# A change to a kernel

A Trainium2 kernel in raw Bass. Each change is traced through the code before it is run; then its result is given, and at the end why.

## The inputs

From the reference program:

~~~python
D_MODEL = 1024
BATCH = 1
SEQ = 1024
DEPTH = 2
N_MEM = 256
D_MAIN = D_MODEL
N_POOL_GROUPS = 4
POOL_WINDOWS = (2, 4, 8, 16)
POOL_GROUP = D_MAIN // N_POOL_GROUPS
FOX_HEADS = 16
FOX_HEAD_DIM = D_MAIN // FOX_HEADS
MEM_HEADS = 4
MEM_HEAD_DIM = 128
D_MEM = MEM_HEADS * MEM_HEAD_DIM
D_MIX = D_MAIN + D_MEM
D_IN = 2 * D_MIX
N_A = DEPTH // 2
N_B = DEPTH - N_A
Q_BLOCK = 128
ALPHA = (2 * DEPTH) ** 0.25
BETA = (8 * DEPTH) ** -0.25
LN_EPS = 1e-5
DEPTH_2 = 1
MIX_WIDTH = D_MODEL
GMLP_WIDTH = MIX_WIDTH // 2
RWKV_WIDTH = MIX_WIDTH - GMLP_WIDTH
HEAD_DIM = 64
GMLP_HEADS = GMLP_WIDTH // HEAD_DIM
RWKV_HEADS = RWKV_WIDTH // HEAD_DIM
CHUNK = 128
DECAY_LORA = 32
ICLR_LORA = 32
GATE_LORA = 96
RWKV_PROJ = 3 * RWKV_WIDTH + DECAY_LORA + ICLR_LORA + GATE_LORA
IN_WIDTH = 2 * GMLP_WIDTH + RWKV_PROJ
N_GROUPS = 4
EXPERTS_PER_GROUP = 8
N_EXPERTS = N_GROUPS * EXPERTS_PER_GROUP
TOP_K = 2
EXPERT_HIDDEN = 512
MOE_BLOCK = 128
RMS_EPS = 1e-6
GN_EPS = 64e-5
def setup_inputs(seed=0):
    out = dict(first_inputs(seed))
    for name, value in second_inputs(seed + 1).items():
        if name != "x":
            out[name + "_2"] = value
    return out
def setup_inputs(seed=0):
    import zlib
    import numpy as np
    out = dict(_drawn_inputs(seed))
    spreads = {}
    factors = {'mem': 2.888,
     'w_mem_kv': 2.747,
     'pool_scale': 3.359,
     'ada_b_2': 4.137,
     'norm1_g_2': 3.245,
     'gmlp_ln_w_2': 8.0,
     'gmlp_ln_b_2': 8.0,
     'gmlp_bs_2': 3.234,
     'rwkv_w2_2': 8.0,
     'rwkv_k_k_2': 21.809,
     'rwkv_k_a_2': 4.827,
     'rwkv_gn_w_2': 8.0,
     'rwkv_gn_b_2': 39.903,
     'norm2_g_2': 3.248,
     'router_group_b_2': 8.0,
     'router_expert_b_2': 25.15}
    for name, (base, spread) in spreads.items():
        noise = np.random.default_rng([zlib.crc32(name.encode()), seed]).standard_normal(out[name].shape)
        drawn = base * np.exp(spread * noise) if base else spread * noise
        out[name] = __import__('jax').numpy.asarray(drawn.astype(out[name].dtype))
    for name, factor in factors.items():
        out[name] = (out[name] * factor).astype(out[name].dtype)
    return out
~~~

## The kernel

This version passes the check below. Parts that the changes do not touch are left out, as marked.

~~~python
import math
from contextlib import ExitStack
import concourse.bass as bass
from concourse import mybir
F32 = mybir.dt.float32
F32R = mybir.dt.float32r
BF16 = mybir.dt.bfloat16
I32 = mybir.dt.int32
U32 = mybir.dt.uint32
ALU = mybir.AluOpType
ACT = mybir.ActivationFunctionType
X = mybir.AxisListType.X
P = 128
D = 1024
S = 1024
NT = S // P
ND = D // P
HALF = 512
NH = S // HALF
# ... lines 20 to 27 left out
MEM_SCALE = 128.0 ** -0.5
# ... lines 29 to 37 left out
        self.banks, self.full, self.free = banks, full, free
        self.n, self.at = 0, {}
    def take(self, key):
        self.at[key] = self.n
        self.n += 1
        before = self.n - len(self.banks)
        return self.banks[self.at[key] % len(self.banks)], (before if before > 0 else None)
    def next(self):
        before = self.n + 1 - len(self.banks)
        return self.banks[self.n % len(self.banks)], (before if before > 0 else None)
    def nth(self, key):
        return self.at[key] + 1
    def bank(self, key):
        return self.banks[self.at[key] % len(self.banks)]
class Chain:
    def __init__(self, sem):
        self.sem, self.n = sem, 0
# ... lines 55 to 62 left out
    def sem(self, name):
        if self.of_stage is None:
            return self.ctx.enter_context(self.nc.semaphore(name))
        self.of_stage.append(self.nc.alloc_semaphore(name=name))
        return self.of_stage[-1]
# ... lines 68 to 79 left out
    bank, free = ring.next()
# ... lines 81 to 85 left out
        self.nc, self.E = nc, E
# ... lines 87 to 91 left out
        E = self.E
# ... lines 93 to 97 left out
        self.nc, self.E, self.used = nc, E, used
# ... lines 99 to 117 left out
        E, cols = self.E, slice(hf * HALF, (hf + 1) * HALF)
# ... lines 119 to 209 left out
def stage_memory_kv(nc, E, A):
    with ExitStack() as st:
        halves, landed = E.kv_w, E.kv_landed
# ... lines 213 to 257 left out
class MemoryAttention:
    def __init__(self, nc, E, layer, ringA, ringD, st):
        self.nc, self.E, self.ringA, self.ringD = nc, E, ringA, ringD
# ... lines 261 to 264 left out
        self.bias = E.sb("mem_bias" + n, [P, NT], ctx=st)
# ... lines 266 to 293 left out
        for hf in range(NH):
# ... lines 295 to 320 left out
        for hf in range(NH):
# ... lines 322 to 324 left out
    def exps(self, act, h):
        nc, ring = self.nc, self.ringA
        for tp in range(NT // 2):
# ... lines 328 to 330 left out
            for j in range(2):
                t = 2 * tp + j
                last = nc.scalar.activation(self.probs[:, t, :], ring.bank(("s", h, tp))[:, j * N_MEM:(j + 1) * N_MEM], ACT.Exp,
                                            bias=self.bias[:, t:t + 1], scale=MEM_SCALE, accum_out=self.total[:, t:t + 1])
# ... lines 335 to 352 left out
        ringA = Ring(E.banks[0:4], E.sem("l0A_full"), E.sem("l0A_free"))
        ringD = Ring(E.banks[4:8], E.sem("l0D_full"), E.sem("l0D_free"))
# ... lines 355 to 486 left out
class NormTurn:
    def __init__(self, nc, E, name, ring, st, rows_set, to, scale, shift):
        self.nc, self.E, self.ring, self.rows_set, self.to, self.scale, self.shift = nc, E, ring, rows_set, to, scale, shift
        self.rows = [E.sb(f"{name}_rows{i}", [P, D], ctx=st) for i in range(2)]
        self.ssq, self.dev, self.inv = (E.sb(f"{name}_{x}", [P, 2], ctx=st) for x in ("ssq", "dev", "inv"))
        self.sq_set, self.dev_set, self.xn_set = (E.sem(f"{name}_{x}") for x in ("sq_set", "dev_set", "xn_set"))
        self.stored = None
# ... lines 494 to 517 left out
    def evacuate(self, act, t, halves=(0, 1)):
        nc, ring = self.nc, self.ring
        for h in halves:
            act.wait_ge(ring.full, ring.nth(("t", t, h)))
            for k in range(4):
                c = 4 * h + k
                last = nc.scalar.activation(self.to[:, c, t * P:(t + 1) * P], ring.bank(("t", t, h))[:, k * P:(k + 1) * P], ACT.Identity,
                                            bias=self.shift[:, c:c + 1], scale=self.scale[:, c:c + 1])
            last.then_inc(ring.free, 1)
def stage_out(nc, E, A, layer, rows_in, rows_out, modulate=False, whole=NY):
    n = f"{layer}"
    with ExitStack() as st:
# ... lines 530 to 541 left out
        shift = E.sb("ln_shift" + n, [P, D], ctx=st)
# ... lines 543 to 546 left out
        NX = 2 if SPLIT else 3
        xs = [E.sb(f"x_tile{n}_{i}", [P, D], ctx=st) for i in range(NX)]
        x_landed = [E.sem(f"x_tile_landed{n}_{i}") for i in range(NX)]
        stored = [E.sem(f"x_stored{n}_{i}") for i in range(NX)]
        ln_landed, x_hi_set, whole_used = E.sem("ln_landed" + n), E.sem("out_x_hi_set" + n), E.sem("whole_used" + n)
        var_set, dev_set, rows_set = E.sem("var_set" + n), E.sem("dev_set" + n), E.sem("rows_set" + n)
        ringD = Ring(E.banks[0:4], E.sem("outD_full" + n), E.sem("outD_free" + n))
        ringA = Ring(E.banks[4:8], E.sem("outA_full" + n), E.sem("outA_free" + n))
        norm = NormTurn(nc, E, "n1", ringA, st, rows_set, E.xT, E.mod[:, ND:2 * ND], E.mod[:, 0:ND]) if modulate else None
        with nc.Block() as block:
            @block.tensor
            def _(pe):
# ... lines 559 to 569 left out
                for t in range(NT):
                    banks = []
# ... lines 572 to 702 left out
class Forget:
    def __init__(self, nc, E, A, ring, room, st):
        self.nc, self.E, self.A, self.ring = nc, E, A, ring
# ... lines 706 to 709 left out
        self.landed, self.stored = E.sem("wf_landed"), E.sem("cum_stored")
# ... lines 711 to 724 left out
        nc, E = self.nc, self.E
        pe.wait_ge(self.set["split"], 1)
        for hf in range(NH):
# ... lines 728 to 734 left out
    def softplus(self, act):
        nc, e, of = self.nc, self.e, self.set
# ... lines 737 to 741 left out
        nc.scalar.activation(e, e, ACT.Ln, bias=self.E.ones[0:FOX_HEADS, 0:1]).then_inc(of["log"], 1)
    def biased(self, dve, link):
        V, ring, of = self.nc.vector, self.ring, self.set
        link(dve, V.memset(self.one, 1.0))
        for hf in range(NH):
# ... lines 747 to 751 left out
    def sums(self, dve, link):
        V, of = self.nc.vector, self.set
# ... lines 754 to 757 left out
def stage_fox(nc, E, A):
# ... lines 759 to 761 left out
    with ExitStack() as st:
# ... lines 763 to 774 left out
        top, bias, total, inv = (E.sb("fox_" + x, [P, 2], ctx=st) for x in ("top", "bias", "total", "inv"))
# ... lines 776 to 1066 left out
        ringA = Ring(E.banks[0:4], E.sem("mA_full"), E.sem("mA_free"))
        ringD = Ring(E.banks[4:8], E.sem("mD_full"), E.sem("mD_free"))
# ... lines 1069 to 1249 left out
RW = 512
HD = 64
NPAIR = RW // P
C = 64
NC = S // C
LORA, GATE_LORA = 32, 96
DECAY = math.exp(-0.5)
LEVELS = 5
UNITS = 4
# ... lines 1259 to 1266 left out
        self.nc, self.E, self.A, self.ring = nc, E, A, ring
# ... lines 1268 to 1273 left out
        self.rows = [E.sb(f"gate_rows{i}", [P, HALF], ctx=st) for i in range(2)]
        self.small, self.stored = E.sem("ada_small"), E.sem("gates_stored")
# ... lines 1276 to 1279 left out
        for to, src in ((self.c_cols[:], A["c_2_cols"]), (self.b[:], A["ada_b_2_cols"]),
                        (gain[:, 0:ND], A["norm1_g_2_cols"]), (gain[:, ND:2 * ND], A["norm2_g_2_cols"])):
# ... lines 1282 to 1284 left out
        for hf in range(2):
# ... lines 1286 to 1294 left out
        for hf in range(2):
# ... lines 1296 to 1302 left out
        V, to = self.nc.vector, self.sum[g % self.SUMS][:]
# ... lines 1304 to 1321 left out
        nc, E, part = self.nc, self.E, self.sum[g % self.SUMS]
        bank, free = self.ring.take(("ada", g))
# ... lines 1324 to 1331 left out
    def take(self, dve, link, g):
        V, E, ring = self.nc.vector, self.E, self.ring
        dve.wait_ge(ring.full, ring.nth(("ada", g)))
        bank = ring.bank(("ada", g))
        if g in self.GATES:
            i, hf = self.GATES.index(g) // 2, g % 2
            dve.wait_ge(self.b_landed[hf], 16 * (i + 1))
            link(dve, V.tensor_tensor(self.rows[hf][:], bank[:], self.rows[hf][:], ALU.add))
            dve.sem_inc(ring.free, 1)
            dve.sem_inc(self.rows_set, 1)
        else:
            V.tensor_tensor(E.mod[:, 4 * g:4 * g + 4], bank[:, 0:4], self.b[:, 4 * g:4 * g + 4], ALU.add).then_inc(ring.free, 1)
    def gains(self, dve, link):
        V, E, ring = self.nc.vector, self.E, self.ring
# ... lines 1346 to 1349 left out
def stage_rwkv_pairs(nc, E, A):
    with ExitStack() as st:
# ... lines 1352 to 1357 left out
        cols = E.sb("rwkv_cols", [P, 12 + 4 * 6], ctx=st)
        mu, w0c, a0c, kkc, kac, rkc = (cols[:, 0:12], *(cols[:, 12 + 4 * i:16 + 4 * i] for i in range(5)))
# ... lines 1360 to 1363 left out
        of_w, of_a = slice(0, LORA), slice(LORA, 2 * LORA)
# ... lines 1365 to 1367 left out
        lw, cl, e2, tmp = (E.sb(x, [P, S], ctx=st) for x in ("lw", "cl", "e2", "tmp"))
        headsel = E.sb("headsel", [P, 2], ctx=st)
        m_up = E.sb("m_up", [P, C], ctx=st)
        m_upeq = E.sb("m_upeq", [P, C], ctx=st)
        m_low0 = E.sb("m_low0", [P, C], ctx=st)
        m_level = E.sb("m_level", [P, LEVELS + 1, C], ctx=st)
        full = E.sb("m_full", [P, P], ctx=st)
        masks_set = E.sem("masks_set")
        r = [E.sb(f"r{i}", [P, S], ctx=st) for i in range(2)]
        k, v, at, bt, rate = (E.sb(x, [P, S], ctx=st) for x in ("k", "v", "at", "bt", "rate"))
        ctr = E.sb("ctr", [P, NC], ctx=st)
        tok = {x: E.sb("tok_" + x, [P, NT, P], ctx=st) for x in "bkv"}
        W = NT * C
        abT, akT, rbT, rkT, Xm, XT, T1 = (E.sb(x, [P, 2, W], ctx=st) for x in ("abT", "akT", "rbT", "rkT", "Xm", "XT", "LX"))
        L = E.sb("L", [P, LEVELS, 2, W], ctx=st)
        aAV, GH = (E.sb(x, [P, 2, NT, 2 * HD], ctx=st) for x in ("aAV", "GH"))
        flat = lambda m: L[:, m - 1, :, :].rearrange("p j n -> p (j n)")
        MTs, Ns, QTs = flat(2), flat(3), flat(4)
        Yi = flat(5).rearrange("p (t n) -> p t n", t=NT)
        ringA = Ring(E.banks[0:4], E.sem("rwA_full"), E.sem("rwA_free"))
        ringD = Ring(E.banks[4:8], E.sem("rwD_full"), E.sem("rwD_free"))
        w_uv = E.sb("w_uv", [P, ND, UVW], ctx=st)
# ... lines 1390 to 1396 stand in the diff
        fill = {("small", 0): 1, ("first", 0): 3}
        for c in range(NPAIR):
            fill |= {("X", c): 1, ("ak", c): 1, ("GH", c): 1, ("N", c): 1}
            if c > 0:
                fill |= {("level", c, 3): 1, ("level", c, 4): 1}
                fill |= {("Yi", c): 2} if c == NPAIR - 1 else {("rk", c): 1, ("level", c, 2): 1}
        units = [(q, t) for q in range(2 * GW // UVW) for t in range(NT)]
        assert sum(fill.values()) == len(units)
        script = [("lora",)]
        front = [("proj", "r"), ("proj", "k"), ("proj", "v"), ("small",), ("sums",)]
        first_front = front[0:2] + front[3:5] + front[2:3]
# ... lines 1408 to 1412 left out
        for c in range(NPAIR):
# ... lines 1414 to 1416 left out
            for m in range(1, LEVELS + 1):
                script.append(("level", c, m))
                script.append(("fill", "level", c, m))
                if c + 1 < NPAIR:
                    f = front[m - 1]
                    script.append((f[0], c + 1, *f[1:]))
# ... lines 1423 to 1428 stand in the diff
                def take(ring, key):
                    bank, free = ring.take(key)
                    wait(pe, ring.free, free)
                    return bank
                def lora():
                    pe.wait_ge(E.w_lora_landed, 16)
                    for i, (lo, n) in enumerate(LORAS):
                        for hf in range(NH):
                            bank = take(ringA, ("lora", i, hf))
# ... lines 1438 to 1441 left out
                def proj(c, kind):
                    m = 3 * c + KIND.index(kind)
                    pe.wait_ge(w_landed[m % NW], 16 * (m // NW + 1))
                    for hf in range(NH):
# ... lines 1446 to 1448 left out
                                                    start=(d == 0), stop=(d == ND - 1))
                        last.then_inc(ringA.full, 1)
                def small_(c):
# ... lines 1452 to 1460 stand in the diff
                    if c == 0:
                        pe.wait_ge(masks_set, E.n_masks)
                    pe.wait_ge(S_["sq"], c + 1)
                    for hf in range(NH):
                        bank = take(ringA, ("n", c, hf))
                        nc.tensor.matmul(bank[:], blocksum[:], tmp[:, hf * HALF:(hf + 1) * HALF], start=True, stop=True).then_inc(ringA.full, 1)
                def turn(c):
                    for x, src in (("v", v), ("k", k), ("b", bt), ("a", at)):
                        if x == "v":
                            pe.wait_ge(S_["shift"], 3 * c + 3)
                        if x == "k":
                            pe.wait_ge(S_["front"], c + 1)
                        for hf in range(NH):
# ... lines 1474 to 1493 left out
                def a_part(c):
                    aT, bT, kT, rT = at, bt, k, r[c % 2]
                    for name, left, right in (("ab", bT, aT), ("X", aT, bT), ("ak", kT, aT), ("rb", bT, rT), ("rk", kT, rT)):
                        banks = [take(ringD, (name, c, j)) for j in range(2)]
                        for t, rows in chunks:
# ... lines 1499 to 1505 stand in the diff
                def level(c, m):
                    for j in range(2):
                        pe.wait_ge(S_["level"], 2 * (LEVELS * c + m - 1) + j + 1)
# ... lines 1509 to 1526 stand in the diff
                    for j in range(2):
                        bank = take(ringA, ("AV", c, j))
                        pe.wait_ge(ringD.free, ringD.nth(("ak", c, j)))
                        for t, rows in chunks:
                            last = nc.tensor.matmul(bank[rows, of(t)], akT[rows, j, of(t)], tok["v"][rows, t, j * HD:(j + 1) * HD], start=True, stop=True)
                        last.then_inc(ringA.full, 1)
                def tail(c):
                    for j in range(2):
                        pe.wait_ge(ringA.free, ringA.nth(("AV", c, j)))
                        pe.wait_ge(ringD.free, ringD.nth(("dXT", c, LEVELS, j)))
                        if j == 1:
                            fill_("GH", c)
                        for th in range(2):
                            bank = take(ringA, ("GH", c, j, th))
                            for t, rows in chunks[8 * th:8 * th + 8]:
                                u = t % UNITS
# ... lines 1543 to 1580 stand in the diff
                         "fill": fill_}
                for name, *args in script:
                    steps[name](*args)
                keep_warm(nc, E, pe, ringA, 10)
            @block.sync
            def _(sp):
                n = 0
                for to, src in ((wa2[of_w, :], A["rwkv_w2_2"][0]), (wa2[of_a, :], A["rwkv_a2_2"][0]),
                                (mu, A["mu_main_cols"]), (mu_x[0][of_w, :], A["mu_w_col"]), (mu_x[0][of_a, :], A["mu_a_col"]), (mu_x[1][:], A["mu_g_col"]),
                                (w0c, A["rwkv_w0_2_cols"]), (a0c, A["rwkv_a0_2_cols"]), (kkc, A["rwkv_k_k_2_cols"]),
# ... lines 1591 to 1664 left out
            def _(pool):
# ... lines 1666 to 1691 left out
                for m in range(0, LEVELS + 1):
# ... lines 1693 to 1698 left out
                    diagonal(m_level[:, m, :])
                done(nc.gpsimd.memset(restart[:], 1.0))
                keep(restart[:].rearrange("p (b n) -> p b n", n=C), [[0, NC], [1, C]], ALU.is_gt, 0, 0)
                done(nc.gpsimd.memset(headsel[:], 1.0))
                keep(headsel[:, 0:1], [[0, 1]], ALU.is_ge, HD - 1, -1)
                keep(headsel[:, 1:2], [[0, 1]], ALU.is_ge, -HD, 1)
                pool.sem_inc(masks_set, E.n_masks)
                for c in range(NPAIR):
# ... lines 1707 to 1713 stand in the diff
                                    pool.wait_ge(S_["stored"], 64 * c)
                            nc.gpsimd.tensor_tensor(L[:, m - 1, j, :].rearrange("p (t n) -> p t n", t=NT), abT[:, j, :].rearrange("p (t n) -> p t n", t=NT),
                                                    m_level[:, m:m + 1, :].broadcast_to([P, NT, C]), ALU.mult).then_inc(S_["level"], 1)
            @block.scalar
            def _(act):
# ... lines 1719 to 1721 left out
                def lora():
                    for i, (_, n) in enumerate(LORAS):
                        for hf in range(NH):
                            bank = got(("lora", i, hf))
                            if i > 0 and hf == 0:
                                act.wait_ge(S_["lora"], i)
                            nc.scalar.copy(z[0:n, 1 + hf * HALF:1 + (hf + 1) * HALF], bank[0:n, :]).then_inc(ringA.free, 1)
                    act.wait_ge(S_["lora"], 1)
                    nc.scalar.activation(xwa[of_w, :], xwa[of_w, :], ACT.Tanh).then_inc(S_["tanh"], 1)
                    act.wait_ge(S_["lora"], 2)
                    nc.scalar.activation(E.xg[:], E.xg[:], ACT.Sigmoid)
                def proj(c, kind):
                    m = 3 * c + KIND.index(kind)
                    for hf in range(NH):
                        bank = got((kind, c, hf))
                        if hf == 0 and m > 0:
# ... lines 1738 to 1745 stand in the diff
                                    act.wait_ge(S_["front"], c)
                                else:
                                    act.wait_ge(ringA.full, ringA.nth(("bonus", c - 1)))
                            nc.scalar.activation(to[:, hf * HALF:(hf + 1) * HALF], bank[:], ACT.Sigmoid, bias=bias[:, c:c + 1]).then_inc(ringA.free, 1)
                    act.wait_ge(S_["shift"], 3 * c + 2)
                    if c > 0:
                        act.wait_ge(S_["front"], c)
                    nc.scalar.activation(tmp[:], k[:], ACT.Square, scale=kkc[:, c:c + 1]).then_inc(S_["sq"], 1)
                def sums(c):
                    for hf in range(NH):
# ... lines 1756 to 1759 left out
                    act.wait_ge(S_["cc"], c + 1)
                    nc.scalar.activation(e2[:], cl[:], ACT.Exp, scale=-1.0).then_inc(S_["exp1"], 1)
                    nc.scalar.activation(cl[:], cl[:], ACT.Exp).then_inc(S_["exp2"], 1)
                    nc.scalar.activation(E.carry[:, c, :], E.carry[:, c, :], ACT.Exp)
                    nc.scalar.activation(lw[:], lw[:], ACT.Exp).then_inc(S_["exp3"], 1)
                def turn(c):
                    for x in "vkba":
                        for hf in range(NH):
                            bank = got(("t" + x, c, hf))
                            if x == "v" and hf == 0 and c > 0:
                                act.wait_ge(S_["rstore"], 16 * c)
                            if x == "a":
                                if hf == 0 and c > 0:
                                    act.wait_ge(ringA.full, ringA.nth(("GH", c - 1, 1, 1)))
                                to = aAV[:, :, 4 * hf:4 * hf + 4, 0:HD].rearrange("p j t n -> p t j n")
                                nc.scalar.copy(to, bank.rearrange("p (t j n) -> p t j n", t=4, j=2)).then_inc(ringA.free, 1)
                            else:
                                nc.scalar.copy(tok[x][:, 4 * hf:4 * hf + 4, :], bank.rearrange("p (t n) -> p t n", t=4)).then_inc(ringA.free, 1)
                    bank = got(("bonus", c))
                    nc.scalar.copy(E.bonus[:, :, 2 * c:2 * c + 2], bank[:, 0:2 * NT].rearrange("p (t j) -> p t j", t=NT)).then_inc(ringA.free, 1)
                turns = iter(units)
                def fill_(*at_):
                    for _ in range(fill.get(at_, 0)):
                        q, t = next(turns)
                        n = q * NT + t
                        bank = got(("uv", q, t))
                        if n >= 2:
# ... lines 1787 to 1792 stand in the diff
                    for j in range(2):
                        bank = got(("AV", c, j))
                        nc.scalar.copy(aAV[:, j, :, HD:2 * HD], bank.rearrange("p (t n) -> p t n", t=NT)).then_inc(ringA.free, 1)
                def level(c, m):
                    for j in range(2):
                        bank = got(("T1", c, m, j))
                        if not (c == 0 and m == 1):
                            before = (c, m - 1) if m > 1 else (c - 1, LEVELS)
                            act.wait_ge(ringD.full, ringD.nth(("dXT", before[0], before[1], j)))
                        nc.scalar.copy(T1[:, j, :], bank[:]).then_inc(ringA.free, 1)
                def tail(c):
                    for j in range(2):
                        if j == 1:
                            fill_("GH", c)
                        for th in range(2):
                            bank = got(("GH", c, j, th))
                            nc.scalar.copy(GH[:, j, 4 * th:4 * th + 4, :], bank.rearrange("p (t n) -> p t n", t=4)).then_inc(ringA.free, 1)
# ... lines 1810 to 1819 left out
            def _(dve):
# ... lines 1821 to 1825 left out
                def lora():
# ... lines 1827 to 1855 left out
                    V.tensor_tensor(lw[:], cl[:], lw[:], ALU.subtract).then_inc(S_["cc"], 1)
                def sums(c):
# ... lines 1858 to 1869 left out
                    link(dve, V.scalar_tensor_tensor(rate[:], R[:], rkc[:, c:c + 1], K[:], ALU.mult, ALU.mult))
                    dve.wait_ge(S_["exp1"], c + 1)
# ... lines 1872 to 1875 left out
                    dve.wait_ge(S_["exp2"], c + 1)
                    link(dve, V.tensor_tensor(R[:], R[:], cl[:], ALU.mult))
                    dve.wait_ge(S_["exp3"], c + 1)
                    V.scalar_tensor_tensor(at[:], at[:], -1.0, lw[:], ALU.mult, ALU.mult).then_inc(S_["front"], 1)
                def turn(c):
                    pass
                def av(c):
                    pass
                def a_part(c):
# ... lines 1885 to 1906 stand in the diff
                        if m < LEVELS:
                            key = ("dX", c, m, j)
                            dve.wait_ge(ringD.full, ringD.nth(key))
                            V.tensor_tensor(Xm[:, j, :], Xm[:, j, :], ringD.bank(key)[:], ALU.add).then_inc(ringD.free, 1)
                        key = ("dXT", c, m, j)
                        dve.wait_ge(ringD.full, ringD.nth(key))
                        V.tensor_tensor(XT[:, j, :], XT[:, j, :], ringD.bank(key)[:], ALU.add).then_inc(ringD.free, 1)
                chunk = lambda to, q: to.rearrange("p (t q n) -> p t q n", q=2, n=HD)[:, :, q, :]
                u3 = lambda x: x.rearrange("p (t n) -> p t n", n=HD)
                def states(c):
                    V = nc.vector
                    for q in range(2):
                        dve.wait_ge(ringD.full, ringD.nth(("MT", c, q)))
                        V.tensor_tensor(chunk(MTs, q), u3(ringD.bank(("MT", c, q))),
                                        E.ident2[:].rearrange("p (o n) -> p o n", o=1).broadcast_to([P, NT, HD]), ALU.add).then_inc(ringD.free, 1)
                    for q in range(2):
                        dve.wait_ge(ringD.full, ringD.nth(("N", c, q)))
                        V.tensor_copy(chunk(Ns, q), u3(ringD.bank(("N", c, q)))).then_inc(ringD.free, 1)
# ... lines 1925 to 1930 left out
                        V.tensor_tensor(chunk(QTs, q), u3(ringD.bank(("Q", c, q))), chunk(r[c % 2][:], q), ALU.add).then_inc(ringD.free, 1)
# ... lines 1932 to 1950 left out
def stage_mix(nc, E, A, rows_in, rows_out, normed_out, y_slots):
# ... lines 1952 to 1954 left out
    with ExitStack() as st:
# ... lines 1956 to 1972 left out
        sq = sb("gn_sq", [P, RW])
        yT_hi, yT_lo = ([sb(f"y2T_{x}{i}", [P, ND, P], F32R) for i in range(2)] for x in ("hi", "lo"))
        NX = 2
# ... lines 1976 to 1990 left out
        ringA = Ring(E.banks[0:2], E.sem("mixA_full"), E.sem("mixA_free"))
        ringO = Ring(E.banks[2:4], E.sem("mixO_full"), E.sem("mixO_free"))
        ringD = Ring(E.banks[4:8], E.sem("mixD_full"), E.sem("mixD_free"))
# ... lines 1994 to 1999 left out
        norm.stored = n_stored
        with nc.Block() as block:
            @block.tensor
            def _(pe):
                def take(ring, key):
                    bank, free = ring.take(key)
                    wait(pe, ring.free, free)
                    return bank
                def chain(c):
# ... lines 2009 to 2015 left out
                    for p in range(NPAIR):
# ... lines 2017 to 2024 left out
                    for h in range(H):
                        last = nc.tensor.matmul(bank[:, h * HD:(h + 1) * HD], wsT[:, h, :], vn[t % 2][:, h * HD:(h + 1) * HD], start=True, stop=True)
                    last.then_inc(ringD.full, 1)
# ... lines 2028 to 2042 stand in the diff
                    pe.wait_ge(sems["ya"], t + 1)
                    pe.wait_ge(sems["yb"], t + 1)
                    for h in range(2):
# ... lines 2046 to 2077 left out
                head = {0: 4, 1: 0, 2: 6}
# ... lines 2079 to 2142 left out
                    sp.wait_ge(sems["rows"], t + 1)
# ... lines 2144 to 2223 left out
                        nc.scalar.activation(sq[:], y[(t - 1) % 2][:, GW:D], ACT.Square).then_inc(sems["sq"], 1)
# ... lines 2225 to 2235 left out
            def _(dve):
# ... lines 2237 to 2239 left out
                heads = lambda ap: ap.rearrange("p (h n) -> p h n", n=HD)
# ... lines 2241 to 2284 left out
                def rwkv_rows(t):
# ... lines 2286 to 2288 left out
                    for j in range(2):
                        head = lambda ap: ap.rearrange("p (c j n) -> p c j n", j=2, n=HD)[:, :, j, :]
# ... lines 2291 to 2299 left out
                    dve.wait_ge(sems["sq"], t + 1)
# ... lines 2301 to 2332 left out
                        ins.then_inc(sems["rows"], 1)
# ... lines 2334 to 2380 left out
def stage_experts(nc, E, A, normed, x_rows, y_slots):
    NR = N_GROUPS + EXPERTS
    with ExitStack() as st:
# ... lines 2384 to 2390 left out
        both = sb("both", [P, NT, EXPERTS], F32R)
# ... lines 2392 to 2395 left out
        before = sb("before", [P, P])
# ... lines 2397 to 2428 left out
        scale, shift = E.mod_rows[:, ND:2 * ND], E.mod_rows[:, 0:ND]
# ... lines 2430 to 2435 left out
        def chunks(ap, x):
# ... lines 2437 to 2525 left out
                    sp.sem_inc(O["through"], 1)
# ... lines 2527 to 2770 left out
                V.tensor_tensor(both[:], one32a[:], one32b[:], ALU.add).then_inc(R["both"], 1)
# ... lines 2772 to 2887 left out
def stage_combine(nc, E, A, y_slots):
    with ExitStack() as st:
# ... lines 2890 to 2893 left out
        sq = sb("c_sq", [P, D])
# ... lines 2895 to 2898 left out
        with nc.Block() as block:
# ... lines 2900 to 2912 left out
            def _(pe):
                right = slice(HALF, D)
# ... lines 2915 to 2943 left out
            def _(dve):
# ... lines 2945 to 2950 left out
                for t in range(NT + 1):
                    if t < NT:
                        left = x[t][:, 0:HALF]
# ... lines 2954 to 2965 left out
def build_program(nc, A):
    with ExitStack() as ctx:
        E = Env(nc, ctx)
        E.psum = ctx.enter_context(nc.psum_tensor("psum", [P, 8 * HALF], F32))
        E.banks = [E.psum[:, i * HALF:(i + 1) * HALF] for i in range(8)]
        E.dve_chain = E.sem("dve_chain")
        E.chain_n = 0
        E.kv_landed = [E.sem(f"mkv_landed{i}") for i in range(2)]
        E.out_stored = E.sem("out_stored")
        E.w0_landed = [E.sem(f"w0_first_landed{i}") for i in range(2)]
        E.wo_first_landed = [E.sem(f"wo_first_landed{i}") for i in range(2)]
        E.wo1_landed = [E.sem(f"wo1_ahead_landed{i}") for i in range(6)]
        E.w_lora_landed = E.sem("w_lora_ahead_landed")
        E.cx_landed = [E.sem(f"cx_landed{t}") for t in range(NT)]
        E.gain_landed = E.sem("final_gain_landed")
        E.mix_ahead = {x: E.sem("mix_ahead_" + x) for x in ("o", "ws", "ln", "small")}
        E.w1_landed = [E.sem(f"w1_landed{i}") for i in range(2)]
        E.ncum_rows = nc.dram_tensor("ncum_rows", (FOX_HEADS, S), F32, kind="Internal").ap()
# ... lines 2984 to 2989 left out
        E.ident = E.sb("ident", [P, P])
        E.ones = E.sb("ones", [P, P])
        E.eps_ln = E.sb("eps_ln", [P, 1])
        E.eps_rms = E.sb("eps_rms", [P, 1])
        E.eps_gn = E.sb("eps_gn", [P, 1])
        E.mod = E.sb("mod", [P, 6 * ND])
        E.mod_rows = E.sb("mod_rows", [P, 2 * ND])
        E.mod_dram = nc.dram_tensor("mod_by_row", (2, D), F32, kind="Internal").ap()
        E.causal = E.sb("causal", [P, P])
        E.icount = E.sb("icount", [P, len(POOL_WINDOWS), PAD])
        E.pool_scale = E.sb("pool_scale", [P, ND])
        E.b_forget = E.sb("b_forget_col", [FOX_HEADS, 1])
        E.gates = nc.dram_tensor("gate_rows_dram", (P, 2 * D), F32, kind="Internal").ap()
# ... lines 3003 to 3007 left out
        halves = lambda name, st: [E.sb(name + n, [P, ND, S], F32R, ctx=st) for n in ("_hi", "_lo")]
# ... lines 3009 to 3101 left out
~~~

## The check

Each version is built for the chip and then run in the instruction-level simulator with its race detector on. The run must end, and the outputs must be finite and agree with the reference within bounds. A version can fail by a data race, a semaphore race, a deadlock, NaN or inf, wrong values, a read of memory that it has not written, or a refusal by the build. The simulator fills memory that was never written with NaN and refuses most reads of bytes that still belong to an earlier tile.

## Change 1, to the kernel above

~~~diff
--- before.py
+++ after.py
@@ -1390,7 +1390,7 @@
         uv_rows = [E.sb(f"uv_rows{i}", [P, UVW], ctx=st) for i in range(2)]
         router_landed = E.sem("router_landed")
         uv_landed, uv_stored = E.sem("w_uv_landed"), [E.sem(f"uv_stored{i}") for i in range(2)]
-        S_ = {x: E.sem("rw_" + x) for x in ("shift", "sq", "cc", "front", "level", "exp1", "exp2", "exp3", "lora", "stored", "tanh", "rstore")}
+        S_ = {x: E.sem("rw_" + x) for x in ("shift", "sq", "cc", "front", "level", "exp1", "exp2", "exp3", "lora", "stored", "tanh", "rstore", "ab")}
         w_in = A["w_in_2"][0].rearrange("(c p) n -> p c n", p=P)
         win = w_in[:, :, 2 * GW:]
         KIND = "rkv"
@@ -1423,6 +1423,7 @@
             script.append(("tail", c))
         chunks = [(t, slice(q * C, (q + 1) * C)) for t in range(NT) for q in range(2)]
         of = lambda t: slice(t * C, (t + 1) * C)
+        other = lambda rows: slice(C - rows.start, P - rows.start)
         with nc.Block() as block:
             @block.tensor
             def _(pe):
@@ -1452,9 +1453,9 @@
                     pe.wait_ge(S_["lora"], 1)
                     pe.wait_ge(S_["tanh"], 1)
                     pe.wait_ge(small, 16 * E.n_small)
-                    for name, rows in (("w", of_w), ("a", of_a)):
-                        for hf in range(NH):
-                            bank = take(ringA, (name, c, hf))
+                    for hf in range(NH):
+                        banks = [take(ringA, (name, c, hf)) for name in "wa"]
+                        for bank, rows in zip(banks, (of_w, of_a)):
                             nc.tensor.matmul(bank[:], wa2[rows, c * P:(c + 1) * P], xwa[rows, hf * HALF:(hf + 1) * HALF],
                                              start=True, stop=True).then_inc(ringA.full, 1)
                 def sums(c):
@@ -1499,7 +1500,8 @@
                             of_chunk = slice(t * P + rows.start, t * P + rows.stop)
                             for j in range(2):
                                 head = slice(j * HD, (j + 1) * HD)
-                                last = nc.tensor.matmul(banks[j][rows, of(t)], left[head, of_chunk], right[head, of_chunk], start=True, stop=True)
+                                to = other(rows) if name == "X" else rows
+                                last = nc.tensor.matmul(banks[j][to, of(t)], left[head, of_chunk], right[head, of_chunk], start=True, stop=True)
                                 if t == NT - 1 and rows.start:
                                     last.then_inc(ringD.full, 1)
                         fill_(name, c)
@@ -1509,18 +1511,18 @@
                         pe.wait_ge(ringD.free, ringD.nth(("X", c, j) if m == 1 else ("dXT", c, m - 1, j)))
                         bank = take(ringA, ("T1", c, m, j))
                         for t, rows in chunks:
-                            last = nc.tensor.matmul(bank[rows, of(t)], L[rows, m - 1, j, of(t)], Xm[rows, j, of(t)], start=True, stop=True)
+                            last = nc.tensor.matmul(bank[rows, of(t)], L[other(rows), m - 1, j, of(t)], Xm[other(rows), j, of(t)], start=True, stop=True)
                         last.then_inc(ringA.full, 1)
                     for j in range(2):
                         pe.wait_ge(ringA.free, ringA.nth(("T1", c, m, j)))
-                        if m < LEVELS:
-                            bank = take(ringD, ("dX", c, m, j))
-                            for t, rows in chunks:
-                                last = nc.tensor.matmul(bank[rows, of(t)], XT[rows, j, of(t)], T1[rows, j, of(t)], start=True, stop=True)
-                            last.then_inc(ringD.full, 1)
-                        bank = take(ringD, ("dXT", c, m, j))
+                        to_X = take(ringD, ("dX", c, m, j)) if m < LEVELS else None
+                        to_XT = take(ringD, ("dXT", c, m, j))
                         for t, rows in chunks:
-                            last = nc.tensor.matmul(bank[rows, of(t)], T1[rows, j, of(t)], XT[rows, j, of(t)], start=True, stop=True)
+                            if m < LEVELS:
+                                last_X = nc.tensor.matmul(to_X[other(rows), of(t)], XT[rows, j, of(t)], T1[rows, j, of(t)], start=True, stop=True)
+                                if t == NT - 1 and rows.start:
+                                    last_X.then_inc(ringD.full, 1)
+                            last = nc.tensor.matmul(to_XT[rows, of(t)], T1[rows, j, of(t)], XT[rows, j, of(t)], start=True, stop=True)
                         last.then_inc(ringD.full, 1)
                 def av(c):
                     pe.wait_ge(ringA.free, ringA.nth(("ta", c, NH - 1)))
@@ -1543,38 +1545,39 @@
                                 last = nc.tensor.matmul(bank[rows, u * P:(u + 1) * P], XT[rows, j, of(t)], aAV[rows, j, t, :], start=True, stop=True)
                             last.then_inc(ringA.full, 1)
                     pe.wait_ge(ringA.free, ringA.nth(("GH", c, 1, 1)))
-                    for q in range(2):
-                        rows = slice(q * C, (q + 1) * C)
-                        bank = take(ringD, ("MT", c, q))
-                        for t in range(NT):
-                            for j in range(2):
-                                o = slice(j * HD, (j + 1) * HD)
-                                last = nc.tensor.matmul(bank[o, of(t)], GH[rows, j, t, 0:HD], tok["b"][rows, t, o], start=True, stop=True)
-                        last.then_inc(ringD.full, 1)
-                    for q in range(2):
-                        rows = slice(q * C, (q + 1) * C)
-                        bank = take(ringD, ("N", c, q))
-                        for t in range(NT):
-                            for j in range(2):
-                                o = slice(j * HD, (j + 1) * HD)
-                                nc.tensor.matmul(bank[o, of(t)], tok["b"][rows, t, o], GH[rows, j, t, HD:2 * HD], start=True, stop=False)
-                                last = nc.tensor.matmul(bank[o, of(t)], tok["k"][rows, t, o], tok["v"][rows, t, o], start=False, stop=True)
-                        last.then_inc(ringD.full, 1)
+                    heads = [slice(j * HD, (j + 1) * HD) for j in range(2)]
+                    halves = [slice(q * C, (q + 1) * C) for q in range(2)]
+                    of_tiles = [(q, rows, j, o) for q, rows in enumerate(halves) for j, o in enumerate(heads)]
+                    banks = [take(ringD, ("MT", c, q)) for q in range(2)]
+                    for t in range(NT):
+                        for q, rows, j, o in of_tiles:
+                            last = nc.tensor.matmul(banks[q][o, of(t)], GH[rows, j, t, 0:HD], tok["b"][rows, t, o], start=True, stop=True)
+                            if t == NT - 1 and j == 1:
+                                last.then_inc(ringD.full, 1)
+                    banks = [take(ringD, ("N", c, q)) for q in range(2)]
+                    for t in range(NT):
+                        for q, rows, j, o in of_tiles:
+                            nc.tensor.matmul(banks[q][o, of(t)], tok["b"][rows, t, o], GH[rows, j, t, HD:2 * HD], start=True, stop=False)
+                        for q, rows, j, o in of_tiles:
+                            last = nc.tensor.matmul(banks[q][o, of(t)], tok["k"][rows, t, o], tok["v"][rows, t, o], start=False, stop=True)
+                            if t == NT - 1 and j == 1:
+                                last.then_inc(ringD.full, 1)
                     fill_("N", c)
-                    for q in range(2):
-                        rows = slice(q * C, (q + 1) * C)
-                        bank = take(ringD, ("Q", c, q))
-                        for t in range(NT):
-                            for j in range(2):
-                                last = nc.tensor.matmul(bank[j * HD:(j + 1) * HD, of(t)], GH[rows, j, t, 0:HD], rbT[rows, j, of(t)], start=True, stop=True)
-                        last.then_inc(ringD.full, 1)
+                    banks = [take(ringD, ("Q", c, q)) for q in range(2)]
+                    for t in range(NT):
+                        for q, rows, j, o in of_tiles:
+                            last = nc.tensor.matmul(banks[q][o, of(t)], GH[rows, j, t, 0:HD], rbT[rows, j, of(t)], start=True, stop=True)
+                            if t == NT - 1 and j == 1:
+                                last.then_inc(ringD.full, 1)
                     for th in range(2):
                         bank = take(ringA, ("Yi", c, th))
-                        for t, rows in chunks[8 * th:8 * th + 8]:
+                        for t in range(UNITS * th, UNITS * (th + 1)):
                             for j in range(2):
-                                to = bank[rows, (t % UNITS) * P + j * HD:(t % UNITS) * P + (j + 1) * HD]
-                                nc.tensor.matmul(to, rbT[rows, j, of(t)], GH[rows, j, t, HD:2 * HD], start=True, stop=False)
-                                last = nc.tensor.matmul(to, rkT[rows, j, of(t)], tok["v"][rows, t, j * HD:(j + 1) * HD], start=False, stop=True)
+                                cols = slice((t % UNITS) * P + j * HD, (t % UNITS) * P + (j + 1) * HD)
+                                for rows in halves:
+                                    nc.tensor.matmul(bank[rows, cols], rbT[rows, j, of(t)], GH[rows, j, t, HD:2 * HD], start=True, stop=False)
+                                for rows in halves:
+                                    last = nc.tensor.matmul(bank[rows, cols], rkT[rows, j, of(t)], tok["v"][rows, t, heads[j]], start=False, stop=True)
                         last.then_inc(ringA.full, 1)
                     fill_("Yi", c)
                 steps = {"lora": lora, "proj": proj, "small": small_, "sums": sums, "turn": turn, "A": a_part, "AV": av, "level": level, "tail": tail,
@@ -1707,7 +1710,7 @@
                     for m in range(1, LEVELS + 1):
                         for j in range(2):
                             if m == 1:
-                                pool.wait_ge(ringD.free, ringD.nth(("ab", c, j)))
+                                pool.wait_ge(S_["ab"], 2 * c + j + 1)
                             if c > 0:
                                 pool.wait_ge(ringA.full, ringA.nth(("T1", c - 1, m, j)))
                                 if m == 2:
@@ -1738,8 +1741,8 @@
                             act.wait_ge(S_["shift"], m)
                         nc.scalar.copy(z[:, 1 + hf * HALF:1 + (hf + 1) * HALF], bank[:]).then_inc(ringA.free, 1)
                 def small_(c):
-                    for name, to, bias in (("w", lw, w0c), ("a", rate, a0c)):
-                        for hf in range(NH):
+                    for hf in range(NH):
+                        for name, to, bias in (("w", lw, w0c), ("a", rate, a0c)):
                             bank = got((name, c, hf))
                             if c > 0 and hf == 0:
                                 if name == "w":
@@ -1787,6 +1790,13 @@
                             act.wait_ge(uv_stored[n % 2], 16 * (n // 2))
                         nc.scalar.copy(uv_rows[n % 2][:], bank[:, 0:UVW]).then_inc(ringA.free, 1)
                 def a_part(c):
+                    if c > 0:
+                        act.wait_ge(S_["level"], 2 * LEVELS * c)
+                    for j in range(2):
+                        act.wait_ge(ringD.full, ringD.nth(("ab", c, j)))
+                        for rows in (slice(0, C), slice(C, P)):
+                            last = nc.scalar.copy(abT[other(rows), j, :], ringD.bank(("ab", c, j))[rows, :])
+                        last.then_inc(S_["ab"], 1)
                     for name in ("ab", "X", "ak", "rb", "rk"):
                         fill_(name, c)
                 def av(c):
@@ -1885,22 +1895,21 @@
                     V = nc.vector
                     if c > 0:
                         dve.wait_ge(ringA.full, ringA.nth(("Yi", c - 1, 1)))
-                        dve.wait_ge(S_["level"], 2 * LEVELS * c)
                     wide = lambda m: m.rearrange("p (o n) -> p o n", o=1).broadcast_to([P, NT, C])
                     u3 = lambda x: x.rearrange("p (t n) -> p t n", t=NT)
-                    for name, to, m in (("ab", abT, m_up), ("X", Xm, m_low0), ("ak", akT, m_up), ("rb", rbT, m_upeq), ("rk", rkT, m_upeq)):
+                    for name, to, m in (("ab", XT, None), ("X", Xm, m_low0), ("ak", akT, m_up), ("rb", rbT, m_upeq), ("rk", rkT, m_upeq)):
                         for j in range(2):
                             key = (name, c, j)
                             dve.wait_ge(ringD.full, ringD.nth(key))
-                            if name != "X":
+                            if name == "ab":
+                                dve.wait_ge(S_["ab"], 2 * c + j + 1)
+                                link(dve, V.tensor_tensor(u3(to[:, j, :]), u3(ringD.bank(key)), m_level[:, 0:1, :].broadcast_to([P, NT, C]), ALU.mult))
+                            if name == "X":
+                                link(dve, V.tensor_tensor(u3(to[:, j, :]), u3(ringD.bank(key)), wide(m[:]), ALU.mult))
+                            if name in ("ab", "X"):
+                                V.tensor_tensor(u3(to[:, j, :]), u3(to[:, j, :]), wide(E.ident2[:]), ALU.add).then_inc(ringD.free, 1)
+                            else:
                                 V.tensor_tensor(u3(to[:, j, :]), u3(ringD.bank(key)), wide(m[:]), ALU.mult).then_inc(ringD.free, 1)
-                                if name == "ab":
-                                    dve.wait_ge(ringD.free, ringD.nth(key))
-                                    link(dve, V.tensor_tensor(u3(XT[:, j, :]), u3(abT[:, j, :]), m_level[:, 0:1, :].broadcast_to([P, NT, C]), ALU.mult))
-                                    link(dve, V.tensor_tensor(u3(XT[:, j, :]), u3(XT[:, j, :]), wide(E.ident2[:]), ALU.add))
-                            else:
-                                link(dve, V.tensor_tensor(u3(Xm[:, j, :]), u3(ringD.bank(key)), wide(m[:]), ALU.mult))
-                                V.tensor_tensor(u3(Xm[:, j, :]), u3(Xm[:, j, :]), wide(E.ident2[:]), ALU.add).then_inc(ringD.free, 1)
                 def level(c, m):
                     V = nc.vector
                     for j in range(2):
@@ -2028,15 +2037,16 @@
                 def rwkv_rows(t):
                     pe.wait_ge(landed["qt"][t % 2], 16 * (t // 2 + 1))
                     pe.wait_ge(sems["T"], min(2 * t + 2, NC))
-                    for j in range(2):
-                        bank = take(ringD, ("y", t, j))
-                        rows = slice(j * HD, (j + 1) * HD)
+                    banks = [take(ringD, ("y", t, j)) for j in range(2)]
+                    for p in range(NPAIR):
                         for q in range(2):
-                            for p in range(NPAIR):
-                                last = nc.tensor.matmul(bank[q * C:(q + 1) * C, p * HD:(p + 1) * HD],
+                            for j in range(2):
+                                rows = slice(j * HD, (j + 1) * HD)
+                                last = nc.tensor.matmul(banks[j][q * C:(q + 1) * C, p * HD:(p + 1) * HD],
                                                         stream["qt"][t % 2][rows, p * P + q * C:p * P + (q + 1) * C],
                                                         T[(2 * t + q) % 5][rows, p * HD:(p + 1) * HD], start=True, stop=True)
-                        last.then_inc(ringD.full, 1)
+                                if p == NPAIR - 1 and q == 1:
+                                    last.then_inc(ringD.full, 1)
                     bank = take(ringD, ("g", t))
                     nc.tensor.matmul(bank[:], E.xg[:, t * P:(t + 1) * P], g2[:], start=True, stop=True).then_inc(ringD.full, 1)
                 def turn(t):
~~~

### Trace

1. The hunks in order.
 - `S_` gains "ab".
 - `other` is added and swaps the partition halves 0:64 and 64:128.
 - PE `small_` goes from name-major to half-major order on ringA.
 - PE `a_part` writes "X" to the other half of its bank.
 - PE `level` reads `L` and `Xm` at the other half, and interleaves dX with dXT.
 - PE `tail` interleaves MT, N, Q and Yi over (q, j).
 - Pool waits on `S_["ab"]` instead of `ringD.free`.
 - ACT `small_` is reordered.
 - ACT `a_part` copies the ab banks into `abT`, halves swapped and unmasked.
 - DVE `a_part` builds `XT` straight from the bank and loses its `S_["level"]` wait.
 - `rwkv_rows` in the mix stage interleaves its two banks.

2. `small_`. PE takes (w,0), (a,0), (w,1), (a,1). ACT calls `got` with hf outer and w, a inner, which is the same order. Four banks hold all four. At hf == 0, w still waits on "front" and a on the "bonus" of c-1, and both were issued earlier. A waiter that names `("w", c, 1)` finds its new number through `at`. This closes.

3. The swapped layout. `other(slice(0,64))` is slice(64,128), and `other(slice(64,128))` is slice(0,64). Chunk q=0 of X lands in partitions 64:128 of bank X. DVE masks and adds `ident2` over all 128 partitions, so `Xm` holds q=0 in its upper half. ACT copies bank rows 0:64 to `abT[64:128]`, so `L` is swapped too. T1 for q=0 contracts `L[64:128]` with `Xm[64:128]` and writes bank rows 0:64. dX contracts `XT[0:64]` with `T1[0:64]` into 64:128, and `Xm += dX` covers all partitions. dXT stays in 0:64. The tail reads only `XT`, in its natural layout. The two halves agree at every printed use.

4. Does any pair of row tiles now write one bank × quadrant?
 - In `level`, row tile 0 writes quadrants 2-3 of `to_X` and 0-1 of `to_XT`. Row tile 1 writes the complements.
 - T1 puts contraction rows 64:128 into quadrants 0-1, and rows 0:64 into 2-3.
 - In "X", the row tile is j and so is the bank. In MT, N and Q both are q.
 - In Yi the rows of input and output are the same half.
 - In the mix stage both are j.

 The Trainium skill's PSUM page measures the collision between row tiles within one bank × quadrant. No such pair arises within one filling of a bank.

5. Accumulation bits in N and Yi. For N at t=0, four `start=True` matmuls go to (bank 0, quadrants 0-1), (0, 2-3), (1, 0-1) and (1, 2-3), and then four `start=False` matmuls to the same places. Could a later start clear an open group? The same page says a first matmul clears its bank only on the quadrants it writes, and the four regions are disjoint. At t=1 the next starts clear bits after t=0's groups have closed, and data stays. Yi opens rows 0:64, then 64:128 of one bank, and then closes both; those quadrants are disjoint as well. Yi's t range is 0..3 and 4..7, as `chunks[8*th:8*th+8]` gave.

6. Full counts. In MT, `t == NT - 1 and j == 1` fires at (0,1) and then (1,1): two increments, in take order. N's fires in the accumulating loop only, and Q's is like MT's. In `level`, at t=7 and rows 64:128, `last_X` increments and then the final dXT does. For m=5 only dXT increments. Matmuls complete in program order by the TensorE page of the skill, so each count covers its bank. The mix increments fall at p=3, q=1 for j=0 and then j=1.

7. Do the early takes block? dXT's bank is now needed before dX runs. At m=2, j=0, the banks four back are dX and dXT of m=1, j=0. DVE frees those on counts already given. MT and N together occupy four banks, and Q waits for MT, which DVE empties first. In the mix stage, the second y bank needs a release by an earlier item in the ring, which under take-order consumption does not need y(t,0). That consumer's lines are partly left out. No printed cycle appears.

8. ACT `a_part`. For c=1 it waits for level 10, which is Pool's ten products of c=0. PE needed those for the levels before tail(0), and ACT has already passed tail(0), so the wait is met. It then waits for ab full, which PE gives without needing a new ACT step after `turn`. DVE waits for `S_["ab"]` at 2c+j+1, then frees. "ak" reuses the ab banks after that release. The chain PE, ACT, DVE, PE has no loop, since the fills follow in the same order on both sides.

9. Who reads `abT`, and is it ordered? ACT writes two halves, and the increment sits on the second copy. The skill calls ScalarE's queue strict FIFO, and `evacuate` likewise signals on its last activation only. Pool waits for 1 and 2 at c=0, and 7 and 8 at c=3, before m=1; later m follow in its own order. The overwrite at c+1 is covered by the ACT level wait. ACT and DVE never read one ab bank together, because DVE waits for that j's signal. Input at partitions 0:64 of PSUM and output at 64:128 of SBUF both start on a quadrant, and both dtypes are 4-byte.

10. The removed DVE wait on "level" guarded `abT`, which DVE no longer writes. DVE's later writes to `L` as MTs, Ns and QTs follow full counts from PE, whose T1 matmuls waited for those Pool products. `XT` and `Xm` keep the wait for `("Yi", c - 1, 1)`. The free increment of ab now sits on the identity add, after the `link` on the product that reads the bank. PE's wait for X free at m=1 is later than both ab releases in DVE order, so `XT` is complete.

11. The lost `m_up`. Formerly `abT` was bank × `m_up`, and each `m_level` then multiplied it. Now `m_level` alone selects the entries. Does it hold only strictly upper blocks? The lines that fill it are left out, so this cannot be settled from print. Nothing printed shows lower entries in it. Both halves were already used with the same row-within-chunk meaning, so swapping them leaves the masks valid.

12. Forecast. The riskiest new access is ACT's unmasked, half-swapped write of `abT` feeding Pool's products; `pool.wait_ge(S_["ab"], 2 * c + j + 1)` closes its order, and the matching swap of `Xm` closes its placement. The residual doubt is the unseen contents of `m_level`, which would give wrong values. No printed line shows a fault, so a pass is expected.

Verdict before the run: it passes the check (chance of passing: 83 in 100).

### Result

The version passed the check. It also gave the right result on a Trainium2 chip.

## Why change 1 passed

A near version failed with a data race:

~~~text
PsumBankConflict: PSUM bank conflict (core 0): Activation READ(psum) and the earlier DVE READ(psum) both use PSUM bank 4, partitions 0-31, and nothing orders them: the earlier instruction is DVE instruction #1546 and engine Activation is only synchronized with DVE instructions through #1545.
Prior Instruction I-19040 : DVE TensorTensor wait:S[rwD_full]>=1 out=[dt.float32@XT_set:[[1024, 128], [1, 512]]] in=[dt.float32@psum_set+2048:[[4096, 128], [1, 512]], dt.float32@m_level_set:[[384, 128], [0, 8], [1, 64]]] op=AluOpType.mult  update:S[dve_chain]++1
[cut]
~~~

From that version to this one:

~~~diff
--- before.py
+++ after.py
@@ -1903,6 +1903,6 @@
                             dve.wait_ge(ringD.full, ringD.nth(key))
                             if name == "ab":
+                                dve.wait_ge(S_["ab"], 2 * c + j + 1)
                                 link(dve, V.tensor_tensor(u3(to[:, j, :]), u3(ringD.bank(key)), m_level[:, 0:1, :].broadcast_to([P, NT, C]), ALU.mult))
-                                dve.wait_ge(S_["ab"], 2 * c + j + 1)
                             if name == "X":
                                 link(dve, V.tensor_tensor(u3(to[:, j, :]), u3(ringD.bank(key)), wide(m[:]), ALU.mult))
~~~

The likeliest break was the "ab" bank, which now has two readers on different engines: ACT copies it into `abT` with halves swapped, and DVE multiplies it by `m_level` into `XT`. Both become ready on the same `ringD.full` count, so that count orders neither against the other. The line that orders them is `dve.wait_ge(S_["ab"], 2 * c + j + 1)`, placed before the DVE product; ACT raises `S_["ab"]` on its second copy, `last.then_inc(S_["ab"], 1)`.

In the near version that wait stood one line lower, after the product. The message names a DVE TensorTensor that waits only on `S[rwD_full]>=1`, reads the bank at `psum_set+2048` and writes `XT_set`, against an Activation read of PSUM bank 4, partitions 0-31, with nothing ordering them. That is the c=0, j=0 product beside ACT's copy.

The deciding rule is on the skill's PSUM page and in the message: two engines may not use one bank × quadrant at once, two reads included. Reuse of the bank is also covered, because DVE frees it only after its wait on ACT.

The swapped halves agree: `L` and `Xm` are both read at `other(rows)`, and dX writes `to_X[other(rows), of(t)]`.

The trace in hindsight. The forecast was right. Step 9 decided it: "ACT and DVE never read one ab bank together, because DVE waits for that j's signal", which is the near version's fault exactly. Step 12 cites the Pool wait for the riskiest access, though the near version shows the DVE wait was the more fragile line.

Step 10 holds in "PE's wait for X free at m=1 is later than both ab releases in DVE order, so `XT` is complete". The X release of the same j covers `Xm` and follows both ab releases, so the conclusion stands; no value is wrong. 

Steps 7 and 11 rested on left-out lines; the pass settles the ring order and the dropped `m_up` for the checked inputs.

To carry over. When a change gives a PSUM bank a second reader on another engine, check that one reader's completion is waited on before the other's first read: a shared "full" count leaves two reads of one bank × quadrant unordered.
